# A change to a kernel

A Trainium2 kernel in raw Bass. Each change is traced through the code before it is run; then its result is given, and at the end why.

## The inputs

From the reference program:

~~~python
D_MODEL = 1024
BATCH = 1
SEQ = 512
DEPTH = 1
DEC_BATCH = 8
DEC_SEQ = 1
PAST_LEN = 256
PAGE_SIZE = 128
HEAD_DIM = 64
H_FOX = 8
H_NSA = 8
H_KV = 2
GQA_GROUP = H_NSA // H_KV
W_FOX = H_FOX * HEAD_DIM
W_NSA = H_NSA * HEAD_DIM
W_KV = H_KV * HEAD_DIM
D_FF = 2816
CMP_STRIDE = 16
CMP_LEN = 32
CMP_RATIO = CMP_LEN // CMP_STRIDE
CMP_HIDDEN = HEAD_DIM
SLC_LEN = 64
SLC_TOPN = 16
WINDOW = 512
ROPE_THETA = 10000.0
Q_BLOCK = 128
EPS = 1e-6
NEG = -1e30
FORCE_SCORE = 1e4
N_PAGES = PAST_LEN // PAGE_SIZE
N_POOL = (5 * DEC_BATCH * N_PAGES + 3) // 4
WIN_BUF = min(WINDOW, PAST_LEN)
IN_SPLITS = (W_FOX, W_FOX, W_FOX, H_FOX, W_NSA, 6 * W_KV, 3 * H_NSA)
IN_COLS = W_FOX * 3 + H_FOX + W_NSA + 6 * W_KV + 3 * H_NSA
kernel_name = 'hymba_fox_nsa_macaron_decode_step'
~~~

The reference program's inputs, by name, type and shape:

~~~text
x_prompt: float32 [1, 512, 1024]
x_sample: float32 [8, 1, 1024]
cache_fox_kv: float32 [1, 20, 128, 2, 8, 64]
cache_fox_logf: float32 [1, 20, 128, 8]
cache_nsa_kv: float32 [1, 20, 128, 4, 2, 64]
state_nsa_win_kv: float32 [1, 8, 256, 2, 2, 64]
page_table: int32 [8, 2]
g_ffn1_pre: float32 [1, 1024]
w_ffn1_gate: float32 [1, 1024, 2816]
w_ffn1_up: float32 [1, 1024, 2816]
w_ffn1_down: float32 [1, 2816, 1024]
g_ffn1_post: float32 [1, 1024]
g_mix_pre: float32 [1, 1024]
w_in: float32 [1, 1024, 2848]
b_fox_f: float32 [1, 8]
w_cmpk_1: float32 [1, 2048, 64]
w_cmpk_2: float32 [1, 64, 64]
pe_cmpk: float32 [1, 32, 64]
w_cmpv_1: float32 [1, 2048, 64]
w_cmpv_2: float32 [1, 64, 64]
pe_cmpv: float32 [1, 32, 64]
g_fox_out: float32 [1, 512]
g_nsa_out: float32 [1, 512]
w_out: float32 [1, 1024, 1024]
g_mix_post: float32 [1, 1024]
g_ffn2_pre: float32 [1, 1024]
w_ffn2_gate: float32 [1, 1024, 2816]
w_ffn2_up: float32 [1, 1024, 2816]
w_ffn2_down: float32 [1, 2816, 1024]
g_ffn2_post: float32 [1, 1024]
~~~

## The kernel

This version passes the check below. Parts that the changes do not touch are left out, as marked.

~~~python
from contextlib import ExitStack
import numpy as np
import concourse.bass as bass
from concourse import mybir
F32 = mybir.dt.float32
F32R = mybir.dt.float32r
BF16 = mybir.dt.bfloat16
I32 = mybir.dt.int32
ALU = mybir.AluOpType
ACT = mybir.ActivationFunctionType
AX = mybir.AxisListType
P = 128
D_MODEL, SEQ, DEC, PAST, PAGE = 1024, 512, 8, 256, 128
TOK = SEQ + DEC
HALF = TOK // 2
DH, HF, HN, HKV = 64, 8, 8, 2
D_FF = 2816
CMP_STRIDE, CMP_LEN = 16, 32
# ... lines 19 to 22 left out
SCALE = DH ** -0.5
# ... lines 24 to 30 left out
XLEN = SEQ + DEC * PAST + CMP_LEN
N_WIN = (XLEN - CMP_LEN) // CMP_STRIDE + 1
KCMP = NEWK + N_CMP_S
ROWS = DEC * HF
# ... lines 35 to 38 left out
BURST_AT = 60
TILES = (["fg"] + ["fq"] * 4 + ["fk"] * 4 + ["fv"] * 4
         + ["nq"] * 4 + ["cmpk", "slck", "wink", "cmpv", "slcv", "winv"])
NB1 = 13
NPROJ = len(TILES)
ROPED = ("nq", "cmpk", "slck", "wink")
AUXED = ROPED + ("fg", "fv", "slcv", "winv")
STACKED = ("fq", "nq", "fk", "slck", "wink")
# ... lines 47 to 58 left out
def const_columns():
    at, out = 0, {}
# ... lines 61 to 72 left out
def transfers():
    out, k = [], 0
    for f in (1, 2):
        part = []
        for kind, g, size, _, gates in ffn_phases():
# ... lines 78 to 85 left out
def of_kind(j, kinds):
    return sum(t in kinds for t in TILES[:j])
PAIRS = 48
PT_SLOTS = 8
def unit(v):
    if v < 4 * HF:
        return True, 2 * (v // 8) + v % 2, 0, v // 2 % 4, v // 8
    w = v - 4 * HF
    return False, 2 * (w // 16) + w % 2, w // 8 % 2, w // 2 % 4, 4 + w // 16
# ... lines 95 to 98 left out
        self.kind, self.g, self.size, before, gates = phase
# ... lines 100 to 114 left out
def layer_kernel(nc, I, O):
    with ExitStack() as ctx:
        made = {}
        def sem(name):
            if name not in made:
                made[name] = ctx.enter_context(nc.semaphore(name))
            return made[name]
# ... lines 122 to 136 left out
            def put(self, name, shape, dt):
                here = self.at
                size = int(np.prod(shape[1:])) * (2 if dt == BF16 else 4)
                self.at += -(-size // 32) * 32
                assert self.at <= self.end, (name, self.at, self.end)
                return nc.alloc_sbuf_tensor_at(name, shape, dt, offset=here)
# ... lines 143 to 149 left out
        identb = fixed.put("identb", [P, P], BF16)
        causalb = fixed.put("causalb", [P, P], BF16)
        selb = fixed.put("selb", [P, HF * P], BF16)
        cumb = fixed.put("cumb", [P, SEQ], BF16)
# ... lines 154 to 164 left out
        H = dense.put("H", [P, KT, TOK], F32)
        xh0 = dense.at
        XH = dense.put("XH", [P, KT, TOK], F32R)
        xl0 = dense.at
        XL = dense.put("XL", [P, KT, TOK], F32R)
        w_at = dense.at
# ... lines 171 to 182 left out
        SQ = ffn.put("SQ", [P, 2, TOK], F32)
        ACC = ffn.put("ACC", [P, TOK], F32)
# ... lines 185 to 193 stand in the diff
        PTS = att.put("PTS", [P, PT_SLOTS, QT, P], F32)
        t0 = att.at
        TR = att.put("TR", [P, 4, TOK], F32)
        r0 = att.at
        PR = att.put("PR", [P, 4, SEQ], F32)
        att.at = r0 + 4 * tile_b
        v_new = att.put("v_new", [DEC, 768], F32)
        HID = [att.put("HIDK", [P, N_WIN], F32), att.put("HIDV", [P, N_WIN], F32)]
        W2 = att.put("W2", [P, 2, P], F32)
        rope = Region(r0, 4 * tile_b)
        RO = rope.put("RO", [P, 2, TOK], F32)
# ... lines 205 to 208 left out
        cum_hi = fgr.put("cum_hi", [P, SEQ], BF16)
# ... lines 210 to 218 left out
        SCT = cs.put("SCT", [P, 2, SEQ], F32)
        SCM = cs.put("SCM", [P, QT, HN, 32], F32)
        PC = cs.put("PC", [P, QT, HN, 32], F32)
        PCT = cs.put("PCT", [P, 2, SEQ], F32)
# ... lines 223 to 229 stand in the diff
        cinv = cv.put("cinv", [P, QT, HN], F32)
        VF = [nc.alloc_sbuf_tensor_at("VF0", [P, 8, 512], F32, offset=xh0),
              nc.alloc_sbuf_tensor_at("VF1", [P, 8, 512], F32, offset=xl0)]
        dq = Region(q0, 32768)
        PZ = [None, None, dq.put("PZW", [P, NPG, DEC * ROWS], F32)]
        SC = [None, None, dq.put("SW", [ROWS, NEWK], F32)]
# ... lines 236 to 244 left out
        EN = dp.put("EN", [ROWS, HKV, DH], F32)
# ... lines 246 to 265 left out
        ps = ctx.enter_context(nc.psum_tensor("ps", [P, 8, 512], F32))
# ... lines 267 to 286 left out
        for d, (_, _, k, n) in enumerate(dmas):
            for j in range(n):
                where[k + j] = (d, j)
        D_F = (0, len(dmas) - FFN_STEPS)
        IT_F = (0, IT_F2)
        def item_width(k):
# ... lines 293 to 295 left out
            for kind, g, size, before, _ in ffn_phases():
# ... lines 297 to 304 left out
        def splitter(eng, part):
            def write(k, par, slot, count, j, width):
                if not isinstance(k, int) or k >= 2:
                    eng.wait_ge(used, k - 1)
                if part == "hi":
                    eng.wait_ge(w_raw[slot], count)
                    nc.scalar.copy(WH[:, par, 0:width], RAW[:, slot, j, 0:width]).then_inc(w_hi, 1)
                else:
                    eng.wait_ge(w_hi, k + 1)
                    nc.vector.tensor_tensor(WL[:, par, 0:width], RAW[:, slot, j, 0:width],
                                            WH[:, par, 0:width], ALU.subtract).then_inc(w_lo, 1)
# ... lines 316 to 327 left out
        def stored_sem(j):
            name, n = STORED[j]
            if name == "nsa" and n < 2:
                return f"nsa{n}_stored"
# ... lines 332 to 337 stand in the diff
        def scale_p(eng, tensor_scalar, u):
            fox, h, br, i, _ = unit(u)
            W = P * (i + 1)
            eng.wait_ge(sem("att_inv"), u + 1)
            c = 3 * h + 1 + br
# ... lines 343 to 348 stand in the diff
            return sum(scaled_by(v) == scaled_by(u) for v in range(u + 1))
        def turn_out(eng, copy, w, name):
            i = unit(w)[3]
# ... lines 352 to 354 left out
            copy(PTS[:, w % PT_SLOTS, 0:i + 1, :],
# ... lines 356 to 358 left out
        def _(sp):
# ... lines 360 to 363 left out
            def stream(first, count):
                for d in range(first, first + count):
# ... lines 366 to 372 left out
            def stream_ffn(f, skip):
                for phase in ffn_phases():
                    kind, g, size, before, _ = phase
                    first = D_F[f] + before
                    if not (skip and before == 0):
                        stream(first, 2)
                    name, idx, k, _ = dmas[first + 2]
                    width = I["w_" + name].shape[-1]
                    with sp.Fori(0, (size - 4) // 2) as i:
                        for j in (0, 1):
                            d = first + 2 + j
# ... lines 384 to 411 left out
            for n in (0, 1):
# ... lines 413 to 417 left out
                sp.dma_start(X[n][:, SEQ + DEC * PAST:XLEN], I["pe"][n]).then_inc(sem(f"cmp_in{n}"), 16)
                sp.wait_ge(sem(f"nsa{n}_stored"), 16)
                sp.dma_start(X[n][:, 0:SEQ], O["nsa"][n, :, 0:SEQ]).then_inc(sem(f"cmp_in{n}"), 16)
# ... lines 421 to 425 left out
            sp.wait_ge(sem("cmp_hid"), 1)
# ... lines 427 to 462 left out
        def _(act):
# ... lines 464 to 493 left out
            def ffn(f, s):
                def body(st):
# ... lines 496 to 510 left out
                    if st.kind == "gu":
                        act.wait_ge(sem("hid"), since("hid", f, st.gate + 1))
                        nc.scalar.copy(row(UH, st.m), HT[:, st.par, :]).then_inc(sem("hid_hi"), 1)
# ... lines 514 to 528 left out
            def stacks(j):
                kind = TILES[j]
                if kind not in STACKED:
                    return
# ... lines 533 to 548 stand in the diff
                if j in STORED:
                    name, n = STORED[j]
                    src = RO[:, of_kind(j, ROPED) % 2, :] if TILES[j] in ROPED else TR[:, j % 4, :]
                    act.dma_start(O[name][n], src).then_inc(sem(stored_sem(j)), 16)
            def late_part(j):
                kind = TILES[j]
                if kind in ROPED:
                    act.wait_ge(sem("roped"), of_kind(j, ROPED) + 1)
                    stacks(j)
                    store(j)
                elif kind in AUXED:
                    act.wait_ge(sem("turned"), of_kind(j, AUXED) + 1)
                    turned = ps[:, 4, :].rearrange("p (a n) -> p a n", a=QT)
                    if kind == "fg":
                        nc.scalar.activation(gates[:, :, :], turned[:, :, 0:24], ACT.Sigmoid)
                        act.wait_ge(sem("new_cleared"), 1)
                        nc.scalar.activation(fg_new[0:24, :], TR[0:24, 0, SEQ:TOK], ACT.Sigmoid).then_inc(
                            sem("turned_out"), 1)
                        return
                    c = 128 * of_kind(j, ("fv",)) if kind == "fv" else 128 * ("slcv", "winv").index(kind)
                    nc.scalar.copy(VT[:, :, c:c + P], turned)
                    n = c if kind == "fv" else 512 + c
                    nc.scalar.copy(v_new[:, n:n + P], ps[0:DEC, 5, 0:P]).then_inc(sem("turned_out"), 1)
# ... lines 572 to 578 left out
            def forget_out():
# ... lines 580 to 582 left out
                nc.scalar.copy(fg_new[32:40, :], LF[4][32:40, SEQ:TOK]).then_inc(sem("lf_new"), 1)
            def project(j0, j1):
                for j in range(j0, j1):
                    if j + 2 < NPROJ:
                        split(IT_PROJ + j + 2)
                    act.wait_ge(sem("projected"), j + 1)
                    kind = TILES[j]
                    if kind != "fg" and kind not in ROPED:
# ... lines 591 to 599 left out
            def pair_out(t):
                act.wait_ge(sem("att_pv"), pairs_until(t))
# ... lines 602 to 608 stand in the diff
                        if v >= 4:
                            act.wait_ge(sem("att_turned"), v - 3)
                        nc.scalar.activation(PR[:, v % 4, 0:W], ps[:, score_bank(v), 0:W], ACT.Exp,
                                             bias=row_max[:, v:v + 1], accum_out=row_sum[:, v:v + 1]).then_inc(
                            sem("att_exp"), 1)
                    if v == BURST_AT:
# ... lines 615 to 621 stand in the diff
                        pair_out(pairs.pop(0))
                for t in pairs:
                    pair_out(t)
            project(0, NB1)
            attention(0, 4 * HF, range(4))
            project(NB1, NPROJ)
            for n in (0, 1):
# ... lines 629 to 652 stand in the diff
                act.wait_ge(sem("cmp_back"), g + 1)
                nc.scalar.copy(PCT[:, g, :], ps[:, 6 + g, :]).then_inc(sem("cmp_pct"), 1)
            for n, (a, b) in enumerate(((0, NEWK), (0, NEWK), (0, NEWK), (NEWK, KCMP))):
                act.wait_ge(sem("d_max"), (1, 3, 4, 4)[n])
                dst = SC[n] if n < 3 else SC[1]
                src = SC[0][:, :] if n == 0 else ps[0:ROWS, 3 if n == 2 else 2, a:b]
                nc.scalar.activation(dst[:, a:b], src, ACT.Exp, bias=dmax[:, n:n + 1],
                                     accum_out=dsum[:, n:n + 1]).then_inc(sem("d_exp"), 1)
            for n in range(3):
                act.wait_ge(sem("d_turned"), n + 1)
                for g in range(NPG):
                    act.wait_ge(sem(f"pz_cleared{n}"), 1)
                    q = nc.scalar.copy(view(PZ[n][:, g, :], 0, [[ROWS + HF, DEC], [1, HF]]),
# ... lines 666 to 699 left out
        def _(dve):
# ... lines 701 to 706 left out
            def low(s, name, t):
                dve.wait_ge(sem("xhi"), since("xhi", s, t + 1))
                src = OT if s == "o" else H
                nc.vector.scalar_tensor_tensor(out=XL[:, t, :], in0=src[:, t, :], scalar=gain(name, t),
                                               in1=XH[:, t, :], op0=ALU.mult, op1=ALU.subtract).then_inc(
# ... lines 712 to 718 left out
            def after(s, name):
                dve.wait_ge(sem("yrstd"), since("yrstd", s, 1))
                for t in range(KT + 2):
                    if t < KT:
# ... lines 723 to 725 left out
                        nc.vector.tensor_tensor(UT[:, t % 2, :], Y[:, t, :], GT[:, 0, :], ALU.mult).then_inc(
# ... lines 727 to 735 left out
            def ffn(f, s):
                def body(st):
                    k = st.M * 2 + IT_F[f]
                    if st.kind == "gu":
                        dve.wait_ge(used, k + 1)
                        nc.vector.tensor_tensor(two(GT[:, st.par, :]), halves(0), two(R1[:, :]),
                                                ALU.mult).then_inc(sem("evac"), 1)
                        split_behind(f, st, 0)
                        dve.wait_ge(used, k + 2)
                        nc.vector.tensor_tensor(two(UT[:, st.par, :]), halves(1), two(R1[:, :]),
                                                ALU.mult).then_inc(sem("evac"), 1)
# ... lines 747 to 751 left out
                        nc.vector.tensor_tensor(HT[:, st.par, :], ST[:, st.par, :], UT[:, st.par, :],
                                                ALU.mult).then_inc(sem("hid"), 1)
# ... lines 754 to 771 left out
            def rope_part(j):
                r = of_kind(j, ROPED)
                dve.wait_ge(sem("turned"), of_kind(j, AUXED) + 1)
                if r >= 1:
                    dve.wait_ge(sem("roped"), r)
                nc.vector.tensor_tensor(two(RS[:, :]), halves(3), two(sin), ALU.mult).then_inc(
                    sem("rope_sin"), 1)
                dve.wait_ge(sem("rope_sin"), r + 1)
                dve.wait_ge(sem("rope_cos"), r + 1)
# ... lines 781 to 807 stand in the diff
                bias = gains[r, KT * len(GAINS):KT * len(GAINS) + 1]
                link(nc.vector.tensor_scalar(LF[0][r, :], TR[r, 0, :], bias, None, ALU.add))
                nc.vector.scalar_tensor_tensor(out=LF[1][r, :], in0=LF[0][r, :], scalar=-1.0, in1=LF[0][r, :],
                                               op0=ALU.mult, op1=ALU.max).then_inc(sem("lf_abs"), 1)
            def forget_gates():
                r = slice(32, 32 + HF)
                dve.wait_ge(sem("lf_ln"), 1)
                nc.vector.scalar_tensor_tensor(out=LF[4][r, :], in0=LF[0][r, :], scalar=0.0, in1=LF[3][r, :],
                                               op0=ALU.min, op1=ALU.subtract).then_inc(sem("lf_done"), 1)
            def forget_sums(step):
                r = slice(32, 32 + HF)
                if step == 0:
                    dve.wait_ge(sem("lf_done"), 1)
                    link(nc.vector.tensor_tensor_scan(LF[1][r, 0:SEQ], view(ones[r, :], 0, [[0, SEQ]]),
                                                      LF[4][r, 0:SEQ], 0.0, ALU.mult, ALU.add))
                elif step == 1:
                    link(nc.vector.tensor_copy(cum_hi[r, :], LF[1][r, 0:SEQ]))
                    dve.wait_ge(sem("new_cleared"), 1)
                    nc.vector.tensor_copy(cumb[0:HF, :], LF[1][r, 0:SEQ])
                elif step == 2:
                    link(nc.vector.tensor_tensor(LF[2][r, 0:SEQ], LF[1][r, 0:SEQ], cum_hi[r, :], ALU.subtract))
                    link(nc.vector.tensor_copy(cumb[r, :], LF[2][r, 0:SEQ]))
                else:
                    link(nc.vector.tensor_tensor(LF[3][r, 0:SEQ], LF[2][r, 0:SEQ], cumb[r, :], ALU.subtract))
                    nc.vector.tensor_copy(cumb[64:64 + HF, :], LF[3][r, 0:SEQ]).then_inc(sem("cum_ready"), 1)
            def cast_constants():
                dve.wait_ge(sem("late_in"), 16)
                nc.vector.tensor_copy(identb[:, :], ident)
                nc.vector.tensor_copy(causalb[:, :], late[:, 0:P])
                nc.vector.tensor_copy(selb[:, :], late[:, P:P + HF * P]).then_inc(sem("bf_ready"), 1)
            def project(j0, j1):
                for j in range(j0, j1 + 1):
                    if j < j1:
                        dve.wait_ge(used, IT_PROJ + j + 1)
                        if j >= 4:
# ... lines 843 to 848 stand in the diff
                                dve.wait_ge(sem("turned_out"), 1)
                        nc.vector.tensor_tensor(two(TR[:, j % 4, :]), halves(j % 2), two(R1[:, :]),
                                                ALU.mult).then_inc(sem("projected"), 1)
                    if j > j0 and TILES[j - 1] in ROPED:
                        rope_part(j - 1)
                    if j < min(j1, NPROJ - 2):
                        split(IT_PROJ + j + 2)
                    if j < j1:
                        dve.wait_ge(sem("projected"), j + 1)
                        if TILES[j] not in ROPED:
# ... lines 859 to 865 left out
                        elif j == 7:
                            cast_constants()
# ... lines 868 to 874 stand in the diff
                        nc.vector.reduce_max(row_max[:, v:v + 1], ps[:, score_bank(v), 0:W], AX.X,
                                             negate=True).then_inc(sem("att_max"), 1)
                    u = v - 1
                    if u0 <= u < u1:
                        dve.wait_ge(sem("att_exp"), u + 1)
                        nc.vector.reciprocal(row_inv[:, u:u + 1], row_sum[:, u:u + 1]).then_inc(
                            sem("att_inv"), 1)
                        if unit(u)[3] >= DVE_SCALES:
                            scale_p(dve, nc.vector.tensor_scalar, u)
                    if v == BURST_AT:
                        dve.wait_ge(sem("cmp_hid"), 1)
# ... lines 886 to 892 stand in the diff
            dve.wait_ge(sem("lf_stored"), 16)
            dve.wait_ge(sem("lf_new"), 1)
            attention(0, 4 * HF)
            project(NB1, NPROJ)
            dve.wait_ge(sem("turned_out"), of_kind(NPROJ, ("fg", "fv", "slcv", "winv")))
            attention(4 * HF, 96)
            dve.wait_ge(sem("qb_cleared"), 1)
            for h in range(HF):
                part = slice(64 * (h % 2), 64 * (h % 2) + 64)
                kv = slice(64 * (h // 4), 64 * (h // 4) + 64)
                nc.vector.tensor_copy(view(QBF[part, h // 2, :], h, [[ROWS + HF, DEC]]), fq_new[part, h // 2, :])
                q = nc.vector.tensor_copy(view(QBN[kv, :], h, [[ROWS + HF, DEC]]), nq_new[part, h // 2, :])
# ... lines 905 to 917 stand in the diff
                q = nc.vector.tensor_copy(VCZ[32 * (h % 4):32 * (h % 4) + 32, h // 2,
                                              64 * (h % 2):64 * (h % 2) + 64],
# ... lines 920 to 929 left out
            nc.vector.tensor_tensor(SCM[:, :, :, :], SCM[:, :, :, :], by_row(cmax), ALU.subtract).then_inc(
# ... lines 931 to 934 left out
            link(nc.vector.tensor_tensor(cinv[:, :, :], view(gates[:, :, :], 0, [[24, QT], [3, HN]]),
                                         csum[:, :, :], ALU.mult))
            link(nc.vector.tensor_tensor(PC[:, :, :, :], PC[:, :, :, :], by_row(cinv), ALU.mult))
            nc.vector.tensor_tensor(PC[:, :, :, :], PC[:, :, :, :], by_tile("cok"), ALU.mult).then_inc(
# ... lines 939 to 942 left out
            for t in range(4):
                dve.wait_ge(sem("cmp_pv"), t + 1)
                dve.wait_ge(sem("att_out"), 8)
                nc.vector.tensor_tensor(OT[:, 4 + t, 0:SEQ], OT[:, 4 + t, 0:SEQ], ps[:, 1 + t, :],
# ... lines 947 to 953 left out
            link(nc.vector.tensor_tensor(GB[:, :, :], view(ps[0:ROWS, 1, :], 0, [[DEC, 4], [1, DEC]]),
                                         view(const("is_b")[0:ROWS, :], 0, [[0, 4], [1, DEC]]), ALU.mult))
# ... lines 956 to 963 left out
            for n, bank, a, b in ((1, 2, 0, NEWK), (3, 2, NEWK, KCMP), (2, 3, 0, NEWK)):
                dve.wait_ge(sem("d_scored"), bank - 1)
                nc.vector.reduce_max(dmax[:, n:n + 1], ps[0:ROWS, bank, a:b], AX.X, negate=True).then_inc(
                    sem("d_max"), 1)
            for n, (buf, a, b) in enumerate(((0, 0, NEWK), (1, 0, NEWK), (2, 0, NEWK), (1, NEWK, KCMP))):
# ... lines 969 to 972 left out
                nc.vector.tensor_scalar(SC[buf][:, a:b], SC[buf][:, a:b], dinv[:, n:n + 1], gate,
                                        ALU.mult, **times).then_inc(sem("d_p"), 1)
# ... lines 975 to 979 left out
            nc.vector.tensor_tensor(PCX[:, :, 0:N_CMP_S],
                                    view(SC[1][:, NEWK:KCMP], 0, [[0, DEC], [1, N_CMP_S]]),
                                    view(const("is_b")[0:ROWS, :], 0, [[1, DEC], [0, N_CMP_S]]),
                                    ALU.mult).then_inc(sem("d_pn"), 1)
# ... lines 984 to 1010 left out
            for t in range(9):
                if t < 8:
                    dve.wait_ge(sem("orstd"), t // 4 + 1)
                    nc.vector.tensor_tensor(OT[:, t, :], OT[:, t, :], OR[:, t // 4, :], ALU.mult).then_inc(
# ... lines 1015 to 1026 left out
        def _(pool):
            nc.gpsimd.memset(fg_new[:, :], 0.0)
            nc.gpsimd.memset(cumb[:, :], 0.0).then_inc(sem("new_cleared"), 1)
# ... lines 1030 to 1039 left out
            def ffn(f, s):
                def body(st):
                    if st.kind == "gu":
                        pool.wait_ge(sem("hid_hi"), since("hid_hi", f, st.gate + 1))
                        nc.gpsimd.tensor_tensor(row(UL, st.m), HT[:, st.par, :], row(UH, st.m),
                                                ALU.subtract).then_inc(sem("hid_lo"), 1)
# ... lines 1046 to 1048 left out
            def project(j0, j1):
                for j in range(j0, j1):
                    if TILES[j] in ROPED:
                        r = of_kind(j, ROPED)
                        pool.wait_ge(sem("projected"), j + 1)
                        if r >= 1:
                            pool.wait_ge(sem("roped"), r)
                        nc.gpsimd.tensor_tensor(RC[:, :], TR[:, j % 4, :], cos, ALU.mult).then_inc(
                            sem("rope_cos"), 1)
            def attention(u0, u1):
                for u in range(u0, u1):
                    if unit(u)[3] < DVE_SCALES:
# ... lines 1061 to 1063 left out
            project(NB1, NPROJ)
            pool.wait_ge(used, IT_OUT)
            nc.gpsimd.memset(QBF[:, :, :], 0.0)
# ... lines 1067 to 1073 stand in the diff
            nc.gpsimd.memset(PZ[2][:, :, :], 0.0).then_inc(sem("pz_cleared2"), 1)
            pool.wait_ge(sem("cmp_pv"), 4)
            nc.gpsimd.memset(PZ[1][:, :, :], 0.0).then_inc(sem("pz_cleared1"), 1)
# ... lines 1077 to 1080 left out
        def _(pe):
# ... lines 1082 to 1084 left out
            def products(par, n, xh, xl, slot, first=True, last=True, kt0=0, arrived=None):
                for kt in range(n):
                    if arrived:
                        arrived(kt)
                    cols = slice(kt * P, kt * P + P)
                    for p, (w, x) in enumerate(((WH, xh), (WH, xl), (WL, xh))):
                        for half in (0, 1):
                            q = nc.tensor.matmul(ps[:, 2 * slot + half, 0:HALF], w[:, par, cols],
                                                 x[:, kt0 + kt, half * HALF:(half + 1) * HALF],
                                                 start=first and kt == 0 and p == 0,
                                                 stop=last and kt == n - 1 and p == 2)
                q.then_inc(used, 1)
            def all_partitions(src, slot, start=True, stop=True):
                for half in (0, 1):
                    q = nc.tensor.matmul(ps[:, 2 * slot + half, 0:HALF], ones,
                                         src[:, half * HALF:(half + 1) * HALF], start=start, stop=stop)
                return q
            def keep_warm(count, bank=7):
                for _ in range(count):
                    nc.tensor.matmul(ps[:, bank, :], cumb[:, 0:P], cumb[:, :], start=True, stop=True)
# ... lines 1105 to 1121 left out
            def ffn(f, before, s):
                def body(st):
                    k = st.M * 2 + IT_F[f]
                    known = st.number
                    if st.kind == "gu":
                        first = known == 0 and st.g == 0
# ... lines 1128 to 1144 left out
                    for e in (0, 1):
# ... lines 1146 to 1149 left out
                        products((IT_F[f] + e) % 2, n, UH, UL, st.par, first=e == 0, last=e == 1, kt0=e * n,
# ... lines 1151 to 1157 left out
            def turn(j):
                kind = TILES[j]
                if kind not in AUXED:
                    return
                src = TR[:, j % 4, :]
                pe.wait_ge(sem("projected"), j + 1)
                if kind in ROPED:
                    if of_kind(j, ROPED):
                        pe.wait_ge(sem("rope_sin"), of_kind(j, ROPED))
                    for half in (0, 1):
                        q = nc.tensor.matmul(ps[:, 6 + half, 0:HALF], const("rot"),
                                             src[:, half * HALF:(half + 1) * HALF], start=True, stop=True)
                    q.then_inc(sem("turned"), 1)
                    return
                n = of_kind(j, ("fg", "fv", "slcv", "winv"))
                if n:
                    pe.wait_ge(sem("turned_out"), n)
                if kind != "fg":
                    nc.tensor.transpose(ps[0:DEC, 5, 0:P], src[:, SEQ:TOK], ident)
                for i in range(QT):
                    q = nc.tensor.transpose(ps[:, 4, i * P:i * P + P], src[:, i * P:i * P + P], ident)
                q.then_inc(sem("turned"), 1)
            def project(j0, j1):
                for j in range(j0, j1):
# ... lines 1182 to 1185 left out
                    products((IT_PROJ + j) % 2, KT, XH, XL, j % 2, arrived=arrived)
                    if j > j0:
# ... lines 1188 to 1208 stand in the diff
                if w >= 2:
                    pe.wait_ge(sem("att_odd_out" if w % 2 else "att_even_out"), w // 2)
                for kb in range(i + 1):
                    q = nc.tensor.transpose(ps[:, 4 + w % 2, kb * P:kb * P + P],
                                            PR[:, w % 4, kb * P:kb * P + P], ident)
                q.then_inc(sem("att_turned"), 1)
            def weigh(n):
                pe.wait_ge(sem("att_even_out"), n + 1)
                pe.wait_ge(sem("att_odd_out"), n + 1)
                fox, _, br, i, t = unit(2 * n)
                first = br == 0 and i == 0
                if first and t >= 2:
                    pe.wait_ge(sem("att_out"), t - 1)
                for kb in range(i + 1):
                    for j in (0, 1):
                        h = unit(2 * n + j)[1]
                        c = h * DH if fox else br * P + (h // 4) * DH
                        q = nc.tensor.matmul(ps[64 * j:64 * j + 64, 6 + t % 2, i * P:i * P + P], VT[:, kb, c:c + DH],
                                             PTS[:, (2 * n + j) % PT_SLOTS, kb, :], start=first and kb == 0,
                                             stop=i == QT - 1 and kb == i and (fox or br == 1),
                                             skip_group_check=True)
                q.then_inc(sem("att_pv"), 1)
# ... lines 1231 to 1237 stand in the diff
                        r, c = slice(64 * kv, 64 * kv + 64), slice(64 * n, 64 * n + 64)
                        q = nc.tensor.matmul(ps[c, 4 + kv, 0:N_WIN], W1[n][r, j, r],
                                             view(X[n][r, :], j, [[CMP_STRIDE, N_WIN]]),
# ... lines 1241 to 1260 stand in the diff
            pe.wait_ge(sem("bf_ready"), 1)
            attention(0, 4 * HF)
# ... lines 1263 to 1269 stand in the diff
            pe.wait_ge(sem("w2_in"), 16)
            pe.wait_ge(sem("cmp_gelu"), 1)
            nc.tensor.matmul(ps[:, 0, 0:N_WIN - 1], W2[:, 0, :], HID[0][:, 0:N_WIN - 1],
                             start=True, stop=True).then_inc(sem("cmp_kv"), 1)
            pe.wait_ge(sem("cmp_gelu"), 2)
            nc.tensor.matmul(ps[0:32, 1, 0:P], HID[1][:, 0:32], W2[:, 1, :],
# ... lines 1276 to 1292 stand in the diff
                    q = nc.tensor.transpose(ps[:, 4 + i // 2, (i % 2) * 256 + g * P:(i % 2) * 256 + g * P + P],
                                            SCT[:, g, i * P:i * P + P], ident)
# ... lines 1295 to 1407 left out
        for part in range(3):
# ... lines 1409 to 1419 left out
def lay_out(x):
# ... lines 1421 to 1434 left out
    for f in (1, 2):
# ... lines 1436 to 1438 left out
        for g, size in enumerate(GROUPS):
            part = items(down[r:r + size * P])
# ... lines 1441 to 1443 left out
    fox = 3 * HF * DH
    nq = fox + HF
    kv = nq + HN * DH
# ... lines 1447 to 1478 left out
def kernel(**inputs):
# ... lines 1480 to 1490 left out
    fox = got["fox"].reshape(2, HF, DH, TOK).transpose(3, 0, 1, 2)
# ... lines 1492 to 1494 left out
    old = got["win_old"].reshape(DEC, PAST, 2, HKV, DH)
# ... lines 1496 to 1503 left out
~~~

## The check

Each version is built for the chip and then run in the instruction-level simulator with its race detector on. The run must end, and the outputs must be finite and agree with the reference within bounds. A version can fail by a data race, a semaphore race, a deadlock, NaN or inf, wrong values, a read of memory that it has not written, or a refusal by the build. The simulator fills memory that was never written with NaN and refuses most reads of bytes that still belong to an earlier tile.

## Change 1, to the kernel above

~~~diff
--- before.py
+++ after.py
@@ -185,9 +185,11 @@
         att = Region(a0, asize)
         OT = att.put("OT", [P, 8, TOK], F32)
         q0 = att.at
-        QST = att.put("QST", [P, 8, 2, SEQ], F32R)
+        QX = att.put("QX", [P, 8, SEQ], F32)
+        q_free = att.at
+        att.at = q0 + 32768
         k0 = att.at
-        KST = att.put("KST", [P, 8, SEQ], F32R)
+        KX = att.put("KX", [P, 8, SEQ], F32)
         v0 = att.at
         VT = att.put("VT", [P, QT, 512], F32)
         p0 = att.at
@@ -223,7 +225,7 @@
         cv = Region(v0, 8192)
         kc_new = cv.put("kc_new", [P, P], F32)
         vc_new = cv.put("vc_new", [P, P], F32)
-        KCS = cv.put("KCS", [P, 2, P], F32R)
+        KC = cv.put("KC", [P, HKV, 32], F32)
         VCZ = cv.put("VCZ", [P, 4, P], F32)
         cmax = cv.put("cmax", [P, QT, HN], F32)
         csum = cv.put("csum", [P, QT, HN], F32)
@@ -332,6 +334,8 @@
             return f"r_stored{of_kind(j, ROPED) % 2}" if TILES[j] in ROPED else f"t_stored{j % 4}"
         def stored_count(j):
             return 16 * (1 + sum(stored_sem(i) == stored_sem(j) for i in STORED if i < j))
+        def nsa_keys(kind, g):
+            return 4 + 2 * ("slck", "wink").index(kind) + g
         POST = {"a": "ffn1_post", "b": "mix_post", "c": "ffn2_post"}
         def score_bank(v):
             return v % 4
@@ -343,6 +347,8 @@
             gate, times = (None, {}) if fox else (gates[:, i, c:c + 1], {"op1": ALU.mult})
             tensor_scalar(PR[:, u % 4, 0:W], PR[:, u % 4, 0:W], row_inv[:, u:u + 1], gate, ALU.mult,
                           **times).then_inc(sem(scaled_by(u)), 1)
+        def cmp_bank(h):
+            return 2 * (h // 4) + h % 2
         def scaled_by(u):
             return "att_scaled_dve" if unit(u)[3] >= DVE_SCALES else "att_scaled_pool"
         def scaled_count(u):
@@ -533,16 +539,16 @@
                 t = j - TILES.index(kind)
                 src = RO[:, of_kind(j, ROPED) % 2, :] if kind in ROPED else TR[:, j % 4, :]
                 if kind in ("fq", "nq"):
-                    for h in range(2):
-                        for half in range(2):
-                            nc.scalar.mul(QST[64 * half:64 * half + 64, 2 * t + h, 0, :],
-                                          src[64 * h:64 * h + 64, 0:SEQ], SCALE)
+                    nc.scalar.mul(QX[:, t if kind == "fq" else 4 + t, :], src[:, 0:SEQ], SCALE)
                     new = fq_new if kind == "fq" else nq_new
                     nc.scalar.mul(new[:, t, :], src[:, SEQ:TOK], SCALE).then_inc(sem("stack_hi"), 1)
                     return
-                first = 2 * t if kind == "fk" else 2 * ("slck", "wink").index(kind)
-                for h in range(2):
-                    nc.scalar.copy(KST[64 * h:64 * h + 64, first + h, :], src[64 * h:64 * h + 64, 0:SEQ])
+                if kind == "fk":
+                    nc.scalar.copy(KX[:, t, :], src[:, 0:SEQ])
+                else:
+                    for g in range(HKV):
+                        part = slice(64 * g, 64 * g + 64)
+                        nc.scalar.copy(KX[part, nsa_keys(kind, g), :], src[part, 0:SEQ])
                 new = fk_new[:, t, :] if kind == "fk" else nk_new[:, ("slck", "wink").index(kind), :]
                 nc.scalar.copy(new, src[:, SEQ:TOK]).then_inc(sem("stack_hi"), 1)
             def store(j):
@@ -602,7 +608,7 @@
                 nc.scalar.copy(OT[:, t, 0:SEQ], ps[:, 6 + t % 2, :]).then_inc(sem("att_out"), 1)
             def attention(u0, u1, pairs):
                 pairs = list(pairs)
-                for v in range(u0, u1 + 3):
+                for v in range(u0, u1 + 4):
                     if v < u1:
                         W = P * (unit(v)[3] + 1)
                         act.wait_ge(sem("att_max"), v + 1)
@@ -615,7 +621,7 @@
                         act.wait_ge(sem("cmp_hid"), 1)
                         nc.scalar.copy(HID[0][0:64, :], ps[0:64, 4, 0:N_WIN])
                         nc.scalar.copy(HID[0][64:128, :], ps[0:64, 5, 0:N_WIN]).then_inc(sem("hid_k_out"), 1)
-                    w = v - 3
+                    w = v - 4
                     if w >= u0 and w % 2:
                         turn_out(act, nc.scalar.copy, w, "att_odd_out")
                     if pairs and w > 2 * pairs_until(pairs[0]) + 2:
@@ -629,24 +635,23 @@
                 act.wait_ge(sem(f"r_stored{n}"), max(stored_count(j) for j in STORED
                                                      if stored_sem(j) == f"r_stored{n}"))
             act.wait_ge(sem("nsa0_stored"), 16)
-            act.wait_ge(sem("stack_lo"), of_kind(NPROJ, STACKED))
+            act.wait_ge(sem("stack_lo"), 2)
             attention(4 * HF, 96, range(4, 8))
             for n in (0, 1):
                 act.wait_ge(sem(("hid_k_out", "hid_v_out")[n]), 1)
                 nc.scalar.activation(HID[n][:, 0:N_WIN - 1], HID[n][:, 0:N_WIN - 1], ACT.Gelu_apprx_tanh,
                                      bias=HID[n][:, N_WIN - 1:N_WIN]).then_inc(sem("cmp_gelu"), 1)
             act.wait_ge(sem("cmp_kv"), 1)
-            act.wait_ge(sem("kc_cleared"), 1)
             for kv in range(HKV):
-                nc.scalar.copy(KCS[64 * kv:64 * kv + 64, kv, 0:32],
-                               ps[64 * kv:64 * kv + 64, 0, 0:32]).then_inc(sem("kc_hi"), 1)
+                part = slice(64 * kv, 64 * kv + 64)
+                nc.scalar.copy(KC[part, kv, :], ps[part, 0, 0:32]).then_inc(sem("kc_same"), 1)
             nc.scalar.copy(kc_new[:, :], ps[:, 0, 32:160]).then_inc(sem("kc_new"), 1)
             act.wait_ge(sem("cmp_kv"), 3)
             nc.scalar.copy(vc_new[:, :], ps[:, 2, 0:P]).then_inc(sem("vc_new"), 1)
             for h in range(HN):
                 act.wait_ge(sem("cmp_scored"), h + 1)
                 nc.scalar.copy(SCT[32 * (h % 4):32 * (h % 4) + 32, h // 4, :],
-                               ps[0:32, h % 4, :]).then_inc(sem("cmp_sct"), 1)
+                               ps[32 * (h % 4):32 * (h % 4) + 32, cmp_bank(h), :]).then_inc(sem("cmp_sct"), 1)
             act.wait_ge(sem("cmp_shift"), 1)
             nc.scalar.activation(PC[:, :, :, :], SCM[:, :, :, :], ACT.Exp).then_inc(sem("cmp_exp"), 1)
             for g in (0, 1):
@@ -781,27 +786,19 @@
                 before = [i for i in STORED if TILES[i] in ROPED and of_kind(i, ROPED) == r - 2]
                 for i in before:
                     dve.wait_ge(sem(stored_sem(i)), stored_count(i))
+                for i in range(NPROJ):
+                    if TILES[i] in ROPED and TILES[i] in STACKED and of_kind(i, ROPED) == r - 2:
+                        dve.wait_ge(sem("stack_hi"), of_kind(i, STACKED) + 1)
                 nc.vector.tensor_tensor(RO[:, r % 2, :], RC[:, :], RS[:, :], ALU.add).then_inc(sem("roped"), 1)
             def stacks(j):
                 kind = TILES[j]
-                if kind not in STACKED:
+                if kind not in ("slck", "wink"):
                     return
-                t = j - TILES.index(kind)
-                src = RO[:, of_kind(j, ROPED) % 2, :] if kind in ROPED else TR[:, j % 4, :]
-                dve.wait_ge(sem("stack_hi"), of_kind(j, STACKED) + 1)
-                if kind in ROPED:
-                    dve.wait_ge(sem("roped"), of_kind(j, ROPED) + 1)
-                for h in range(2):
-                    part = slice(64 * h, 64 * h + 64)
-                    if kind in ("fq", "nq"):
-                        for half in range(2):
-                            q = nc.vector.scalar_tensor_tensor(
-                                out=QST[64 * half:64 * half + 64, 2 * t + h, 1, :], in0=src[part, 0:SEQ],
-                                scalar=SCALE, in1=QST[part, 2 * t + h, 0, :], op0=ALU.mult, op1=ALU.subtract)
-                    else:
-                        n = (2 * t if kind == "fk" else 2 * ("slck", "wink").index(kind)) + h
-                        q = nc.vector.tensor_tensor(KST[64 - 64 * h:128 - 64 * h, n, :], src[part, 0:SEQ],
-                                                    KST[part, n, :], ALU.subtract)
+                src = RO[:, of_kind(j, ROPED) % 2, :]
+                dve.wait_ge(sem("roped"), of_kind(j, ROPED) + 1)
+                for g in range(HKV):
+                    q = nc.vector.tensor_copy(KX[64 - 64 * g:128 - 64 * g, nsa_keys(kind, g), :],
+                                              src[64 * g:64 * g + 64, 0:SEQ])
                 q.then_inc(sem("stack_lo"), 1)
             def forget_arguments():
                 r = slice(32, 32 + HF)
@@ -843,6 +840,8 @@
                             old = j - 4
                             if old in STORED and TILES[old] not in ROPED:
                                 dve.wait_ge(sem(stored_sem(old)), stored_count(old))
+                            if TILES[old] in STACKED and TILES[old] not in ROPED:
+                                dve.wait_ge(sem("stack_hi"), of_kind(old, STACKED) + 1)
                             if TILES[old] in AUXED:
                                 dve.wait_ge(sem("turned"), of_kind(old, AUXED) + 1)
                             if TILES[old] == "fg":
@@ -868,7 +867,7 @@
                     if j > j0 and TILES[j - 1] in ROPED:
                         stacks(j - 1)
             def attention(u0, u1):
-                for v in range(u0, u1 + 3):
+                for v in range(u0, u1 + 4):
                     if v < u1:
                         W = P * (unit(v)[3] + 1)
                         dve.wait_ge(sem("att_scored"), v + 1)
@@ -886,7 +885,7 @@
                         nc.vector.tensor_copy(HID[1][64:128, :], ps[64:128, 5, 0:N_WIN])
                         nc.vector.tensor_copy(HID[1][0:64, :], ps[64:128, 4, 0:N_WIN]).then_inc(
                             sem("hid_v_out"), 1)
-                    w = v - 3
+                    w = v - 4
                     if w >= u0 and w % 2 == 0:
                         turn_out(dve, nc.vector.tensor_copy, w, "att_even_out")
             project(0, NB1)
@@ -905,13 +904,11 @@
             q.then_inc(sem("qb_filled"), 1)
             for b in range(KF_SLOTS):
                 nc.vector.tensor_copy(KF[:, b, :, PAST], fk_new[:, :, b]).then_inc(sem("kf_new"), 1)
-            dve.wait_ge(sem("kc_hi"), HKV)
+            dve.wait_ge(sem("kc_same"), HKV)
             dve.wait_ge(sem("kc_new"), 1)
             for kv in range(HKV):
-                nc.vector.tensor_tensor(KCS[64 - 64 * kv:128 - 64 * kv, kv, 0:32],
-                                        ps[64 * kv:64 * kv + 64, 0, 0:32],
-                                        KCS[64 * kv:64 * kv + 64, kv, 0:32], ALU.subtract).then_inc(
-                    sem("kc_lo"), 1)
+                nc.vector.tensor_copy(KC[64 - 64 * kv:128 - 64 * kv, kv, :],
+                                      ps[64 * kv:64 * kv + 64, 0, 0:32]).then_inc(sem("kc_other"), 1)
             dve.wait_ge(sem("cmp_kv"), 2)
             dve.wait_ge(sem("vc_cleared"), 1)
             for h in range(HN):
@@ -1067,7 +1064,6 @@
             nc.gpsimd.memset(QBN[:, :], 0.0).then_inc(sem("qb_cleared"), 1)
             attention(4 * HF, 96)
             pool.wait_ge(sem("att_pv"), PAIRS)
-            nc.gpsimd.memset(KCS[:, :, :].bitcast(F32), 0.0).then_inc(sem("kc_cleared"), 1)
             nc.gpsimd.memset(VCZ[:, :, :], 0.0).then_inc(sem("vc_cleared"), 1)
             nc.gpsimd.memset(PZ[0][:, :, :], 0.0).then_inc(sem("pz_cleared0"), 1)
             pool.wait_ge(sem("cmp_scored"), HN)
@@ -1188,21 +1184,22 @@
                         turn(j - 1)
                 turn(j1 - 1)
             def scores(v):
-                fox, h, br, i, _ = unit(v)
+                fox, _, br, i, _ = unit(v)
                 W = P * (i + 1)
-                n = max(W, 2 * P)
-                k = h if fox else 2 * br + h // 4
                 if v >= 4:
-                    pe.wait_ge(sem("att_exp"), v - 3)
-                bank = ps[:, score_bank(v), :]
-                for part in (0, 1):
-                    nc.tensor.matmul(bank[:, 0:n], QST[:, h, part, i * P:i * P + P], KST[:, k, 0:n],
-                                     start=part == 0, stop=False, skip_group_check=True)
-                if fox:
-                    nc.tensor.matmul(bank[:, 0:W], selb[:, h * P:h * P + P], cumb[:, 0:W],
-                                     start=False, stop=False, skip_group_check=True)
-                nc.tensor.matmul(bank[:, W - P:W], identb[:, :], causalb[:, :], start=False, stop=True,
-                                 skip_group_check=True).then_inc(sem("att_scored"), 1)
+                    pe.wait_ge(sem("att_exp"), v - 2)
+                for j in (0, 1):
+                    h, part = unit(v + j)[1], slice(64 * j, 64 * j + 64)
+                    q, k = (h // 2, h // 2) if fox else (4 + h // 2, 4 + 2 * br + h // 4)
+                    nc.tensor.matmul(ps[:, score_bank(v + j), 0:W], QX[part, q, i * P:i * P + P], KX[part, k, 0:W],
+                                     start=True, stop=False, skip_group_check=True)
+                for j in (0, 1):
+                    h, bank = unit(v + j)[1], ps[:, score_bank(v + j), :]
+                    if fox:
+                        nc.tensor.matmul(bank[:, 0:W], selb[:, h * P:h * P + P], cumb[:, 0:W],
+                                         start=False, stop=False, skip_group_check=True)
+                    nc.tensor.matmul(bank[:, W - P:W], identb[:, :], causalb[:, :], start=False, stop=True,
+                                     skip_group_check=True).then_inc(sem("att_scored"), 1)
             def turn_p(w):
                 i = unit(w)[3]
                 pe.wait_ge(sem(scaled_by(w)), scaled_count(w))
@@ -1231,7 +1228,7 @@
             def windows():
                 for n in (0, 1):
                     pe.wait_ge(sem(f"cmp_in{n}"), 16 * (3 + NPAGE))
-                pe.wait_ge(sem("att_even_out"), (BURST_AT - 4) // 2 + 1)
+                pe.wait_ge(sem("att_even_out"), (BURST_AT - 4) // 2)
                 pe.wait_ge(sem("att_odd_out"), (BURST_AT - 4) // 2)
                 for j in range(CMP_LEN):
                     for kv, n in ((0, 0), (1, 1), (0, 1), (1, 0)):
@@ -1241,20 +1238,21 @@
                                              start=j == 0, stop=j == CMP_LEN - 1, skip_group_check=True)
                 q.then_inc(sem("cmp_hid"), 1)
             def attention(u0, u1):
-                for v in range(u0, u1 + 3):
+                for v in range(u0, u1 + 4, 2):
                     if v < u1:
                         scores(v)
                     if v == BURST_AT:
                         windows()
                         pe.wait_ge(sem("hid_k_out"), 1)
                         pe.wait_ge(sem("hid_v_out"), 1)
-                    if v - 3 >= u0:
+                    if v - 4 >= u0:
+                        turn_p(v - 4)
                         turn_p(v - 3)
-                    if v % 2 == 0 and v - 6 >= u0:
+                    if v - 6 >= u0:
                         weigh((v - 6) // 2)
                 weigh(u1 // 2 - 1)
             project(0, NB1)
-            pe.wait_ge(sem("stack_lo"), of_kind(NB1, STACKED))
+            pe.wait_ge(sem("stack_hi"), of_kind(NB1, STACKED))
             pe.wait_ge(sem("projected"), NB1)
             pe.wait_ge(sem("turned_out"), of_kind(NB1, ("fg", "fv", "slcv", "winv")))
             pe.wait_ge(sem("cum_ready"), 1)
@@ -1263,7 +1261,8 @@
             pe.wait_ge(sem("att_out"), 4)
             pe.wait_ge(sem("att_even_out"), 2 * HF)
             project(NB1, NPROJ)
-            pe.wait_ge(sem("stack_lo"), of_kind(NPROJ, STACKED))
+            pe.wait_ge(sem("stack_hi"), of_kind(NPROJ, STACKED))
+            pe.wait_ge(sem("stack_lo"), 2)
             pe.wait_ge(sem("projected"), NPROJ)
             pe.wait_ge(sem("turned_out"), of_kind(NPROJ, ("fg", "fv", "slcv", "winv")))
             attention(4 * HF, 96)
@@ -1276,17 +1275,16 @@
                              start=True, stop=True).then_inc(sem("cmp_kv"), 1)
             nc.tensor.matmul(ps[:, 2, 0:P], HID[1][:, 32:160], W2[:, 1, :],
                              start=True, stop=True).then_inc(sem("cmp_kv"), 1)
-            pe.wait_ge(sem("kc_lo"), 2)
+            pe.wait_ge(sem("kc_same"), HKV)
+            pe.wait_ge(sem("kc_other"), HKV)
             pe.wait_ge(sem("kc_new"), 1)
             pe.wait_ge(sem("vc_placed"), 1)
             pe.wait_ge(sem("vc_new"), 1)
             for h in range(HN):
-                if h >= 4:
-                    pe.wait_ge(sem("cmp_sct"), h - 3)
-                for part in (0, 1):
-                    q = nc.tensor.matmul(ps[:, h % 4, :], KCS[:, h // 4, :], QST[:, h, part, :],
-                                         start=part == 0, stop=part == 1)
-                q.then_inc(sem("cmp_scored"), 1)
+                part = slice(64 * (h % 2), 64 * (h % 2) + 64)
+                nc.tensor.matmul(ps[32 * (h % 4):32 * (h % 4) + 32, cmp_bank(h), :], KC[part, h // 4, :],
+                                 QX[part, 4 + h // 2, :], start=True, stop=True,
+                                 skip_group_check=True).then_inc(sem("cmp_scored"), 1)
             pe.wait_ge(sem("cmp_sct"), HN)
             for i in range(QT):
                 for g in (0, 1):
~~~

### Trace

1. Hunks in order.
- Allocation: `QST` becomes `QX` [P,8,SEQ] F32, 16384 bytes per partition, with `att.at = q0 + 32768` keeping the old end. `KST` becomes `KX`, same size.
- cv region: `KCS` (1024 bytes) becomes `KC` [P,2,32] F32 (256 bytes).
- Helpers: `nsa_keys`, `cmp_bank`.
- ACT `stacks`: fills QX and KX and increments `stack_hi`.
- ACT `attention`: range to `u1 + 4`, turn-out lag 3 becomes 4.
- ACT tail: `stack_lo` wait becomes 2, `kc_cleared` wait goes, `KC` copies increment `kc_same`, SCT reads per-head quadrants.
- DVE: new `stack_hi` waits before RO and TR reuse; `stacks` only for slck and wink; lag 4; `KC` other halves increment `kc_other`.
- Pool: `KCS` memset removed.
- PE: `scores` does two units, the loop steps by 2 and turns two units, the `windows` wait drops by one, compressed scores use tiles.

2. Space. QX ends at q0+16384 and `k0` still starts at q0+32768. KX is 8·512·4 = 16384 bytes, as KST was. KC is smaller than KCS, so later names in cv move down by 768 bytes. No growth.

3. Does KX hold the right head on both partition halves? For fk, `KX[:, t, :]` puts head 2t on rows 0-63 and 2t+1 on rows 64-127. For slck, ACT writes `KX[part, nsa_keys(kind, g), :]` on g's own half, and DVE writes `KX[64 - 64 * g:128 - 64 * g, ...]` from the same source rows. Slots 4,5 serve slck and 6,7 wink. In `scores`, `k = 4 + 2*br + h//4` names that slot. `unit(v + j)[1]` is even for j=0 and odd for j=1, matching `part`. Heads agree.

4. Is KX complete before it is read? PE waits `stack_hi` to `of_kind(NPROJ, STACKED)` and `stack_lo` to 2; slck and wink are the only two increments of the latter. ACT, whose exps overwrite PR over RO, also waits `stack_lo` 2. Those waits cover both halves.

5. Reuse of RO and TR by DVE after ACT's stacking: the added waits take `of_kind(i, STACKED) + 1`, the count after that tile's single increment. RO of slck (r=5) and wink (r=6) would be overwritten at r=7 and r=8, which do not exist: four nq and three key tiles give r=0..6. No reuse remains unguarded there.

6. PSUM of the paired scores. The two row tiles (rows 0-63 and 64-127) write `score_bank(v)` and `score_bank(v+1)`, different banks. The Trainium skill states that different row tiles may not write one bank at once, and here they do not. Bank reuse at v=4: `att_exp` ≥ 2, meaning units 0 and 1, exactly the owners of banks 0 and 1. Each exp follows its reduce_max through `att_max`, so both readers are finished.

7. Compressed scores. `cmp_bank` gives h=0..7 banks 0,1,0,1,2,3,2,3 and partitions 32·(h%4). Heads 0 and 2 share bank 0 but use the same row tile and quadrants 0 and 2. ACT reading quadrant 0 while PE writes quadrant 2 is clean by the Trainium skill's bank × quadrant rule. `kc_same`, `kc_other`, `kc_new`, `vc_placed` and `vc_new` cover the earlier readers of banks 0, 1 and 2.

8. Removed `kc_cleared`: ACT now writes KC over VT after `cmp_kv` 1. That matmul follows every `weigh` on PE, and the Trainium skill says matmuls complete in program order. ACT has also waited `att_pv` in `pair_out`. KC needs no clearing, since all 64 rows on both halves get written.

9. Pipeline, first trips. PE v=0 and v=2 score units 0-3. PE v=4 scores 4,5, then `turn_p(0)` and `turn_p(1)`. ACT v=4 waits `if v >= 4: act.wait_ge(sem("att_turned"), v - 3)`, i.e. 1, met by `turn_p(0)` in that PE trip. So ACT's exp of unit v now depends on turns made in the *same* PE trip as `scores(v)`, after it. Formerly `turn_p(v-4)` belonged to the trip before.

10. Ordinary middle trip, PE v=40: scores 40,41 need `att_exp` 38, then `turn_p(36)` needs its scale and even outs through 34, and `turn_p(37)` needs odd outs through 35, which come from ACT trip 39. ACT's exp(39) needs `att_turned` 36, units 0-35, turned in PE trip 38. No cycle. Last trip v=u1+2 turns u1-2 and u1-1, and the final `weigh(u1 // 2 - 1)` closes.

11. The burst trip, v = `BURST_AT` = 60, lies in `attention(4 * HF, 96)`. PE trip 58 ended with `turn_p(54)` and `turn_p(55)`, so `att_turned` stands at 56 (units 0-55). PE trip 60 goes: `scores(60)`, `windows()`, `pe.wait_ge(sem("hid_k_out"), 1)`, `pe.wait_ge(sem("hid_v_out"), 1)`, and only then `turn_p(v - 4)`, i.e. unit 56. `windows()` itself needs even outs 28 (units 0-54, DVE trip 58) and odd outs 28 (through 55, ACT trip 59). ACT's exp(59) needs `att_turned` 56, met. So the windows run and `cmp_hid` rises.

12. Who raises `hid_k_out`? ACT, in its trip v=60, after the exp block: `nc.scalar.copy(HID[0][64:128, :], ...).then_inc(sem("hid_k_out"), 1)`. Before that, in the same trip, ACT must pass `act.wait_ge(sem("att_turned"), v - 3)` = 57. Count 57 is the increment of `turn_p(56)`. PE will not issue it until `hid_k_out` is 1. Could another instruction raise either semaphore? The only printed increments are `q.then_inc(sem("att_turned"), 1)` in `turn_p` and the copy above. ScalarE runs its queue in order, so the copy cannot pass the wait.

13. Same point before the change: at v=59 PE had done `turn_p(56)`, so 57 was reached before PE waited for `hid_k_out`. DVE's side is no obstacle now: up to `hid_v_out` its trip 60 needs only `att_scored` 61, `att_exp` 60 (exp(59)) and `cmp_hid`, so `hid_v_out` comes. The cycle is between PE and ACT alone.

14. Weighing. Data placement, bank use and the replaced waits hold on the printed lines. The circular wait at v=60 depends on no timing: PE holds `turn_p(56)` for `hid_k_out`, ACT holds `hid_k_out` for `turn_p(56)`. It arises on every schedule, and no earlier certain fault was found. The forecast is a deadlock in the second attention call.

Verdict before the run: it deadlocks (chance of passing: 3 in 100).

### Result

The version deadlocked.

~~~text
DeadlockException: Deadlock detected!
simulate(): machine quiescent with 21 timeline(s) still parked — deadlock:
  core 0 I-2174: parked on SemWait { wait: SyncWait { sync_type: semaphore, id: 171, ant_name: Some("att_turned"), wait_mode: sem_ge_imm, wait_value: Some(57), wait_reg: None }, receive_overhead_ns: 8 }
  core 0 I-4147: parked on SemWait { wait: SyncWait { sync_type: semaphore, id: 171, ant_name: Some("att_turned"), wait_mode: sem_ge_imm, wait_value: Some(57), wait_reg: None }, receive_overhead_ns: 11 }
  core 0 I-5384: parked on SemWait { wait: SyncWait { sync_type: semaphore, id: 212, ant_name: Some("att_inv"), wait_mode: sem_ge_imm, wait_value: Some(65), wait_reg: None }, receive_overhead_ns: 35 }
[cut]
~~~

## Trying a fix

Steps 11 to 13 found this fault. The message parks I-2174 and I-4147 on `att_turned` 57, the increment of `turn_p(56)`, and I-5384 on `att_inv` 65. ACT must raise `hid_k_out` before its exp wait in trip 60, keeping the paired turns.

~~~diff
--- before.py
+++ after.py
@@ -610,4 +610,8 @@
                 pairs = list(pairs)
                 for v in range(u0, u1 + 4):
+                    if v == BURST_AT:
+                        act.wait_ge(sem("cmp_hid"), 1)
+                        nc.scalar.copy(HID[0][0:64, :], ps[0:64, 4, 0:N_WIN])
+                        nc.scalar.copy(HID[0][64:128, :], ps[0:64, 5, 0:N_WIN]).then_inc(sem("hid_k_out"), 1)
                     if v < u1:
                         W = P * (unit(v)[3] + 1)
@@ -618,8 +622,4 @@
                                              bias=row_max[:, v:v + 1], accum_out=row_sum[:, v:v + 1]).then_inc(
                             sem("att_exp"), 1)
-                    if v == BURST_AT:
-                        act.wait_ge(sem("cmp_hid"), 1)
-                        nc.scalar.copy(HID[0][0:64, :], ps[0:64, 4, 0:N_WIN])
-                        nc.scalar.copy(HID[0][64:128, :], ps[0:64, 5, 0:N_WIN]).then_inc(sem("hid_k_out"), 1)
                     w = v - 4
                     if w >= u0 and w % 2:
~~~

ACT reaches the moved copies after exp 59 and turn-out 55. PE needs only `att_exp` 58 and 28 outs of each parity for the windows, and DVE needs exp 59 for `hid_v_out`, so `turn_p(56)` follows and exp 60 passes. Banks 4 and 5 stay guarded by both hid semaphores. No count or space changes. The remaining risk is a race or wrong value in the compressed scores or later left-out lines, which the deadlock hid. Chance of passing: 82 in 100.

The patched version passed the check.

The run confirms that the deadlock is gone and no second fault shows; the patched version was not run on a chip. The patch cures the cycle and gives up no overlap that change 1 still had: its exp 60 already had to wait for `turn_p(56)`, which PE issues after the windows. Corrections: "PE needs only" omits the `cmp_in{n}` waits, and "ACT must raise" is too strong: on the printed lines both turns could precede `windows()`, if that waits for 29 outs of each parity, and DVE and ACT turn units 56 and 57 out before they wait for `cmp_hid`. That variant was not run, and `turn_out` has left-out lines.

## Why change 1 failed

The deciding rule comes from the code: a wait is met only by its increments, and each engine's queue runs in order. In the first kernel PE turned `v - 3`, so unit 56 was turned in trip 59, before the burst. The Trainium skill calls ScalarE's queue strict FIFO and keeps TensorE's matmuls in program order, so a chip should hang too (not run).

The trace in hindsight. The forecast was right, by the real cause. Steps 11 and 12 decided it, and step 13 rightly names the old `v - 3` turn as the protection.

The patched version keeps the rest of the change, so its pass in the simulator settles, for that check, the doubts closed in steps 2 to 10 on layout, stacking waits, banks and the removed memset. Steps 10 and 11 count DVE's and ACT's `turn_out` without its left-out wait lines; the verdict did not rest on them.

To carry over. When a software pipeline's loop is regrouped into steps of two or its lag is changed, recount at every special trip which unit each engine has finished before it blocks. Check that a handshake's increment does not sit behind a wait that only the blocked engine's later work can meet.
